# A change to a kernel

A Trainium2 kernel in Tile. Each change is traced through the code before it is run; then its result is given, and at the end why.

## The inputs

From the reference program:

~~~python
D_MODEL = 1024
BATCH = 1
SEQ = 512
DEPTH = 2
N_GROUPS = 4
GROUP_HEADS = 4
GROUP_WIDTH = D_MODEL // N_GROUPS
HEAD_DIM = GROUP_WIDTH // GROUP_HEADS
MIX_WIDTH = N_GROUPS * GROUP_WIDTH
CONV_WIDTH = 3
RWKV_DECAY_RANK = 64
RWKV_ICLR_RANK = 64
RWKV_GATE_RANK = 128
RWKV_GN_EPS = 64e-5
RET_CHUNK = 128
MLA_Q_RANK = 384
MLA_KV_RANK = 128
MLA_NOPE = 64
MLA_ROPE = 32
MLA_V = 64
ATTN_BLOCK = 128
D_FF = 2816
ROPE_BASE = 10000.0
NORM_EPS = 1e-6
MAX_POS_OFFSET = 4096
IN_SPLITS = (
    GROUP_WIDTH, GROUP_WIDTH, GROUP_WIDTH,
    GROUP_WIDTH, GROUP_WIDTH, GROUP_WIDTH,
    RWKV_DECAY_RANK, RWKV_DECAY_RANK,
    RWKV_ICLR_RANK, RWKV_ICLR_RANK,
    RWKV_GATE_RANK,
    GROUP_WIDTH, GROUP_WIDTH, GROUP_WIDTH, GROUP_WIDTH,
    MLA_Q_RANK, MLA_KV_RANK + MLA_ROPE,
)
IN_WIDTH = sum(IN_SPLITS)
kernel_name = 'hybrid_parallel_mixer_encoder'
~~~

The reference program's inputs, by name, type and shape:

~~~text
x: float32 [1, 512, 1024]
positions: int32 [1, 512]
ffn1_norm: float32 [2, 1024]
ffn1_w_gate: float32 [2, 1024, 2816]
ffn1_w_up: float32 [2, 1024, 2816]
ffn1_w_down: float32 [2, 2816, 1024]
mix_norm: float32 [2, 1024]
w_in: float32 [2, 1024, 3488]
w_out: float32 [2, 1024, 1024]
conv_w: float32 [2, 3, 256]
rwkv_w0_f: float32 [2, 256]
rwkv_w0_b: float32 [2, 256]
rwkv_w2_f: float32 [2, 64, 256]
rwkv_w2_b: float32 [2, 64, 256]
rwkv_a0_f: float32 [2, 256]
rwkv_a0_b: float32 [2, 256]
rwkv_a2_f: float32 [2, 64, 256]
rwkv_a2_b: float32 [2, 64, 256]
rwkv_g2: float32 [2, 128, 256]
rwkv_k_k: float32 [2, 256]
rwkv_k_a: float32 [2, 256]
rwkv_r_k: float32 [2, 4, 64]
rwkv_lnx_g: float32 [2, 256]
rwkv_lnx_b: float32 [2, 256]
ret_gn_g: float32 [2, 256]
mla_q_a_norm: float32 [2, 384]
mla_q_b: float32 [2, 384, 384]
mla_kv_a_norm: float32 [2, 128]
mla_kv_b: float32 [2, 128, 512]
ffn2_norm: float32 [2, 1024]
ffn2_w_gate: float32 [2, 1024, 2816]
ffn2_w_up: float32 [2, 1024, 2816]
ffn2_w_down: float32 [2, 2816, 1024]
final_norm: float32 [1024]
~~~

## The kernel

This version passes the check below. Parts that the changes do not touch are left out, as marked.

~~~python
import math
from contextlib import ExitStack
import numpy as np
import concourse.bass as bass
import concourse.tile as tile
from concourse import mybir
F32 = mybir.dt.float32
F32R = mybir.dt.float32r
I32 = mybir.dt.int32
AF = mybir.ActivationFunctionType
ALU = mybir.AluOpType
AX = mybir.AxisListType
P = 128
D = 1024
KD = D // P
T = 512
NT = T // P
L = 2
FF = 2816
NF = FF // P
HALF = NF // 2
W = 256
AHEAD = 4000
PIECE = 512
MLA_TAGS = (("mm", "mm", "mm"), ("mm", "mm", "mm"), ("b", "a", "mm"), ("b", "a", "mm"))
H = 4
N = 64
C = 64
NC = T // C
QR = 384
EPS = 1e-6
GN_EPS = 64e-5
C0 = math.exp(-0.5)
CX, CB, CC = 0, 256, 512
RR, RK, RV = 768, 1024, 1280
WD, AD, GD = 1536, 1664, 1792
TQ, TK, TV, TG = 1920, 2176, 2432, 2688
QA, CKV, KR = 2944, 3328, 3456
WOUT = [0, 1, 4, 5, 2, 3, 6, 7]
VEC = {}
# ... lines 41 to 54 left out
CON = {}
def _consts():
    p = np.arange(P)
    parts = []
    def add(name, a):
        a = np.asarray(a, np.float32).reshape(P, -1)
        CON[name] = (sum(x.shape[1] for x in parts), a.shape[1])
        parts.append(a)
    add("ident", np.eye(P))
    add("hm2", np.stack([p < 64, p >= 64], 1))
    add("ones", np.ones((P, 1)))
    s = np.zeros((P, P))
    for r in range(64):
        s[r, (r % 32)::32] = 1.0
    add("krsum", s)
    i64 = np.arange(64)
    row = (p % 64)[:, None]
    for par in range(2):
        f = [row <= i64, row < i64]
        b = [row >= i64, row > i64]
        add(f"gm{par}", np.concatenate((f + b[::-1]) if par == 0 else (f[::-1] + b), 1))
    add("nm", np.concatenate([row < i64, row > i64], 1))
    t = np.arange(T)
    add("sm", np.broadcast_to((t % C != 0), (P, T)))
    inv_r = (10000.0 ** (-np.arange(32) / 32)).astype(np.float32)
    inv_m = (10000.0 ** (-np.arange(16) / 16)).astype(np.float32)
    ir = inv_r[p % 32]
    im = inv_m[p % 16]
    one, zero = np.ones(P), np.zeros(P)
    sg_r = np.where(p % 64 < 32, -1.0, 1.0)
    add("rc", np.stack([ir, 0.25 * one, math.pi / 2 * one, one], 1))
    add("rs", np.stack([ir, zero, zero, sg_r], 1))
    is_cos = (p % 64) < 32
    sg_m = np.where(p % 32 < 16, -1.0, 1.0)
    add("mt", np.stack([im, np.where(is_cos, 0.25, 0.0), np.where(is_cos, math.pi / 2, 0.0),
                        np.where(is_cos, 1.0, sg_m)], 1))
    lg = np.log(1.0 - 2.0 ** (-5.0 - np.arange(H, dtype=np.float64)))
    kd = np.zeros((P, NT, H))
    for tt in range(NT):
        j = (tt % 2) * P + p
        e = (256 - j) if tt < 2 else j
        kd[:, tt, :] = np.exp(e[:, None] * lg[None])
    add("kd", kd)
    c = np.concatenate(parts, 1)
    big = []
    u = np.arange(384)
    for h in range(H):
        big.append(np.exp(lg[h] * np.abs(u[None] - 128 - p[:, None])))
    qd = np.zeros((P, 2, T))
    for j in range(2):
        for e in range(2):
            ex = np.where(t < 256, 256 - t, t - 256)
            qd[64 * e:64 * e + 64, j] = np.exp(ex * lg[2 * j + e])[None]
    big.append(qd.reshape(P, -1))
    return c.astype(np.float32), np.concatenate(big, 1).astype(np.float32)
_consts()
class K:
    NV, NFS = 19, 26
    def __init__(self, ctx, tc, I, out, dbg=None):
        self.ctx, self.tc, self.nc, self.I, self.out = ctx, tc, tc.nc, I, out
        self.dbg = dbg or {}
    def dump(self, name, ap):
        if name in self.dbg:
            self.nc.sync.dma_start(self.dbg[name], ap)
    def setup(self):
        tc, nc, I = self.tc, self.nc, self.I
        e = self.ctx.enter_context
        self.per = e(tc.tile_pool(name="per", bufs=1))
        self.ring = e(tc.tile_pool(name="ring", bufs=2))
        self.tmp = e(tc.tile_pool(name="tmp", bufs=2))
        self.psp = e(tc.tile_pool(name="ps", bufs=2, space=bass.MemoryType.PSUM))
        self.dr = e(tc.tile_pool(name="dr", bufs=2, space=bass.MemoryType.DRAM))
        per = self.per
        self.vec = per.tile([P, _vec_layout()], F32, name="vec")
        nc.sync.dma_start(self.vec, I["vec"])
        warm = self.tmp.tile([P, 1], F32, name="warm", bufs=1)
        nc.vector.memset(warm, 0.0)
        nc.scalar.activation(warm, warm, AF.Copy, scale=1.0)
        self.x = [self.ft(f"x{d}") for d in range(KD)]
        first = self.ring.tile([P, 2048], F32, name="w_raw", tag="w_raw", bufs=2)
        self.first = first
        for d in range(KD):
            nc.sync.dma_start(self.x[d], I["xT"][:, d, :])
            if d in (0, 3):
                q = 512 * (d // 3)
                nc.sync.dma_start(first[:, q:q + 512], I["gu1"][0, 0][:, q:q + 512])
        nc.sync.dma_start(first[:, 1024:2048], I["gu1"][0, 0][:, 1024:2048])
        self.con_t = per.tile([P, I["con"].shape[1]], F32, name="con_t")
        nc.sync.dma_start(self.con_t, I["con"])
        self.rc = per.tile([P, T], F32, name="rc")
        self.rs = per.tile([P, T], F32, name="rs")
        self.mt = per.tile([P, T], F32, name="mt")
    def vt(self, name, shape=(P, 2, T), dt=F32):
        return self.per.tile(list(shape), dt, name=name, tag="v", bufs=self.NV)
    def ft(self, name, shape=(P, T), dt=F32):
        return self.per.tile(list(shape), dt, name=name, tag="f", bufs=self.NFS)
    def ht(self, name, shape=(P, 2, T), dt=F32):
        return self.per.tile(list(shape), dt, name=name, tag="h", bufs=KD)
    def ps(self, name, tag, shape=(P, T)):
        return self.psp.tile(list(shape), F32, name=name, tag=tag, bufs={"mm": 3, "a": 2, "b": 3}[tag])
    def con(self, name):
        a, n = CON[name]
        return self.con_t[:, a:a + n]
    def v(self, name, l, j=0):
        c = VEC[(name, l)] + j
        return self.vec[:, c:c + 1]
    def rope_tables(self):
        nc, V, A = self.nc, self.nc.vector, self.nc.scalar
        M = 1.5 * 2.0 ** 23
# ... lines 164 to 170 left out
        for key, dst in (("rc", self.rc), ("rs", self.rs), ("mt", self.mt)):
# ... lines 172 to 181 left out
            V.tensor_scalar(ang, ang, -lim, None, ALU.max)
            A.activation(dst, ang, AF.Sin, scale=col(3))
    def rsqrt(self, out, ss, n, scale, eps, who="r", op=ALU.add):
        V = self.nc.vector
        v = self.tmp.tile([P, 16], F32, name="rq_v", tag="rq_v" + who)[:, :n]
        t = self.tmp.tile([P, 16], F32, name="rq_t", tag="rq_t" + who)[:, :n]
        r = self.tmp.tile([P, 16], F32, name="rq_r", tag="rq_r" + who)[:, :n]
        V.tensor_scalar(v, ss, scale, eps, ALU.mult, op)
        V.tensor_scalar(r.bitcast(I32), v.bitcast(I32), 1, None, ALU.logical_shift_right)
        V.tensor_scalar(r.bitcast(I32), r.bitcast(I32), -1.0, float(0x5f3759df), ALU.mult, ALU.add)
        for i in range(3):
            V.tensor_tensor(t, r, r, ALU.mult)
            V.scalar_tensor_tensor(t, t, -0.5, v, ALU.mult, ALU.mult)
            V.scalar_tensor_tensor(out if i == 2 else r, t, 1.5, r, ALU.add, ALU.mult)
    def bcast(self, ps, nat):
        for tt in range(NT):
            m = self.nc.tensor.matmul(ps[:, P * tt:P * tt + P], nat[:, tt:tt + 1].to_broadcast([P, P]),
                                      self.con("ident"), start=True, stop=True)
        return m
    def bcast2(self, ps, src, t):
        nc = self.nc
        nc.vector.tensor_copy(t.rearrange("p (t h n) -> p t h n", t=NT, h=2),
                              src.unsqueeze(3).to_broadcast([P, NT, 2, N]))
        for tt in range(NT):
            nc.tensor.transpose(ps[:, P * tt:P * tt + P], t[:, P * tt:P * tt + P], self.con("ident"))
    def norm_part(self, d, gain, l, square=True):
        nc, V, A = self.nc, self.nc.vector, self.nc.scalar
        x = self.x[d]
# ... lines 210 to 212 left out
        if gain == "final_norm":
            self.norm_square(d, True)
            o = self.ft("o")
            A.activation(o, x, AF.Copy, scale=self.v(gain, 0, d))
            self.xo.append(o)
            return
        hl = self.ht(f"xg{d}", dt=F32R)
        g = self.v(gain, l, d)
        A.activation(hl[:, 0], x, AF.Copy, scale=g)
        V.scalar_tensor_tensor(hl[:, 1], x, g, hl[:, 0].bitcast(F32), ALU.mult, ALU.subtract)
        self.xh.append(hl[:, 0])
        self.xl.append(hl[:, 1])
        if square:
            self.norm_square(d)
    def norm_square(self, d, last=False):
        nc, A, x = self.nc, self.nc.scalar, self.x[d]
        if d == 0:
            A.activation(self.acc, x, AF.Square)
        else:
            self.sq = self.ft("sq")
            A.activation(self.sq, x, AF.Square)
            if d < KD - 1 or not last:
                nc.gpsimd.tensor_tensor(self.acc, self.acc, self.sq, ALU.add)
    def norm_sum(self, last=False):
# ... lines 237 to 239 left out
        for i, a in enumerate((acc, self.sq)[:1 + last]):
            for tt in range(NT):
                c = NT * i + tt
                m = nc.tensor.matmul(ps[:, c:c + 1], a[:, P * tt:P * tt + P], self.con("ones"), start=True, stop=True)
        rn = self.tmp.tile([P, NT], F32, name="rn", tag="rn")
        ss = ps[:, 0:NT]
        if last:
            ss = self.tmp.tile([P, NT], F32, name="ss", tag="m_s2", bufs=1)
# ... lines 248 to 252 left out
    def norm_spread(self, last=False):
        nc, V = self.nc, self.nc.vector
        pb = self.ps("pb", "a")
        m = self.bcast(pb, self.rn)
        rb = self.tmp.tile([P, T], F32, name="rb", tag="rb", bufs=1)
        (nc.scalar.copy if last else V.tensor_copy)(rb, pb)
        self.rb, self.pb = rb, pb
        return m
    def split(self, raw, n, piece=1024):
        hi = self.ring.tile([P, 1024], F32R, name="w_hi", tag="w_hi", bufs=2)[:, :n]
        lo = self.ring.tile([P, 1024], F32R, name="w_lo", tag="w_lo", bufs=2)[:, :n]
        with self.tc.high_priority(offset=AHEAD):
            for a in range(0, n, piece):
                s = slice(a, min(a + piece, n))
                self.split_hi = self.nc.scalar.copy(hi[:, s], raw[:, s])
                self.nc.vector.tensor_tensor(lo[:, s], raw[:, s], hi[:, s].bitcast(F32), ALU.subtract)
        return hi, lo
    def load(self, src, n):
        raw = self.ring.tile([P, 2048], F32, name="w_raw", tag="w_raw", bufs=2)[:, :n]
        self.nc.sync.dma_start(raw, src)
        return raw
    def mm3(self, ps, hi, lo, xh, xl, start, stop):
        T_ = self.nc.tensor
        T_.matmul(ps, hi, xh, start=start, stop=False)
        T_.matmul(ps, hi, xl, start=False, stop=False)
        T_.matmul(ps, lo, xh, start=False, stop=stop)
    def ffn(self, l, which, then, between=None):
        nc, V, A = self.nc, self.nc.vector, self.nc.scalar
        wgu, wdn = self.I[f"gu{which}"], self.I[f"dn{which}"]
        for half in range(2):
            gh, gl = [], []
            for f in range(HALF):
# ... lines 285 to 290 left out
                for o, ps in ((0, pg), (1, pu)):
                    hi, lo = self.split(raw[:, 1024 * o:1024 * o + 1024], 1024, 512 if begin else 1024)
                    if begin and o == 1:
                        with self.tc.issue_after(self.split_hi.ins):
# ... lines 295 to 307 left out
                V.tensor_tensor(g, pu, s, ALU.mult)
                hl = self.vt(f"g{f}", dt=F32R)
                A.copy(hl[:, 0], g)
                V.tensor_tensor(hl[:, 1], g, hl[:, 0].bitcast(F32), ALU.subtract)
# ... lines 312 to 329 left out
WIN = {}
WIN_COLS = []
def _win_layout():
    for name, start, n in (("wd", WD, 1), ("ad", AD, 1), ("k", RK, 2), ("r", RR, 2), ("gd", GD, 1), ("kr", None, 1),
                           ("ckv", CKV, 1), ("qa", QA, 3), ("cc", CC, 2), ("cx", CX, 2), ("cb", CB, 2),
                           ("tq", TQ, 2), ("tk", TK, 2), ("tg", TG, 2)):
        WIN[name] = (len(WIN_COLS), n)
        for i in range(n):
            if start is None:
                kr = np.arange(KR, KR + 32)
                sw = np.concatenate([kr[16:], kr[:16]])
                WIN_COLS.append(np.concatenate([kr, sw, kr, sw]))
            else:
                WIN_COLS.append(np.arange(start + P * i, start + P * i + P))
_win_layout()
class Mixers:
    def __init__(self, k, l):
        self.k, self.l = k, l
        self.nc, self.tc = k.nc, k.tc
    def run(self):
        k, l, nc = self.k, self.l, self.nc
        self.xs = xs = k.dr.tile([P, KD, T], F32, name="xs")
# ... lines 352 to 364 left out
        for j in range(2):
            self.y_split(j, self.yc[j], k.vt(f"ys{j}", dt=F32R))
        self.retention()
        self.rwkv_norm()
# ... lines 369 to 374 left out
    def x_back(self):
        k = self.k
        for d in range(0, KD, 2):
            t = k.vt("x2")
            for i in range(2):
                k.x[d + i] = t[:, i]
                self.nc.sync.dma_start(k.x[d + i], self.xs[:, d + i])
# ... lines 382 to 397 left out
    def proj_nat(self, idx, dst):
# ... lines 399 to 401 left out
        mm = self.nc.tensor.matmul
        for tt in range(NT):
            ps = k.ps("pn", "mm")[:, 0:W]
            sl = slice(P * tt, P * tt + P)
            for d in range(KD):
                hi, lo = pieces[d // 4]
                q = slice(256 * (d % 4), 256 * (d % 4) + 256)
                mm(ps, k.xh[d][:, sl], hi[:, q], start=d == 0, stop=False)
                mm(ps, k.xh[d][:, sl], lo[:, q], start=False, stop=False)
                mm(ps, k.xl[d][:, sl], hi[:, q], start=False, stop=d == KD - 1)
            self.nc.vector.tensor_scalar(dst(tt), ps, self.rn[:, tt:tt + 1], None, ALU.mult)
    def y_split(self, i, y, hl):
        self.nc.scalar.copy(hl[:, 0], y)
        self.nc.vector.tensor_tensor(hl[:, 1], y, hl[:, 0].bitcast(F32), ALU.subtract)
        self.y[i] = hl
    def w_out(self, span, then=None):
        k, l, nc = self.k, self.l, self.nc
        for d in range(KD):
            a, b = span(d)
            raw = k.load(k.I["wo"][l, d][:, P * a:P * b], P * (b - a))
            hi, lo = k.split(raw, P * (b - a))
            ps = k.ps("po", "b" if then is None else "mm")
            for n in range(b - a):
                y = self.y[WOUT[a + n]]
# ... lines 426 to 429 left out
    def conv(self):
        k, l, nc, V = self.k, self.l, self.nc, self.nc.vector
        G = nc.gpsimd
# ... lines 433 to 454 left out
    def retention_in(self):
        k, l, nc, V, A, G = self.k, self.l, self.nc, self.nc.vector, self.nc.scalar, self.nc.gpsimd
        def roped(name, j, scale):
            ps = self.proj(name, j)
            t = k.ft("ro_t")
# ... lines 460 to 466 left out
            V.tensor_tensor(t, t, sw, ALU.add)
            if scale is not None:
                V.tensor_scalar(t, t, scale, None, ALU.mult)
            return t
        self.rq = [roped("tq", j, None) for j in range(2)]
# ... lines 472 to 483 left out
    def retention(self):
        k, l, nc, V, A, G = self.k, self.l, self.nc, self.nc.vector, self.nc.scalar, self.nc.gpsimd
        mm = nc.tensor.matmul
# ... lines 487 to 489 left out
        for j in range(2):
            big = k.ring.tile([P, 2048], F32, name="ret_big", tag="w_raw", bufs=2)
# ... lines 492 to 514 left out
            for e in range(2):
                h = 2 * j + e
                r = slice(64 * e, 64 * e + 64)
                for c in range(2):
                    i = slice(256 * c, 256 * c + 256)
                    ms = k.ft("ret_ms")
                    ps = k.ps("ret_ps", "mm")
                    for s in range(2):
                        jt = 2 * c + s
                        mm(ps[:, 256 * s:256 * s + 256], kk[j][r, P * jt:P * jt + P], q[j][r, i], start=True, stop=True)
                    for s in range(2):
                        V.tensor_tensor(ms[:, 256 * s:256 * s + 256], ps[:, 256 * s:256 * s + 256],
                                        toe[e][:, 128 - 128 * s:384 - 128 * s], ALU.mult)
                    mm(po[r, i], st[r, N * (1 - c):N * (1 - c) + N], qd[r, i], start=True, stop=False)
                    for s in range(2):
                        jt = 2 * c + s
                        mm(po[r, i], vv(jt)[:, N * h:N * h + N], ms[:, 256 * s:256 * s + 256],
                           start=False, stop=s == 1)
            o, sq = k.ft("ret_o"), k.ft("ret_sq")
            V.tensor_tensor(o, po, self.rg[j], ALU.mult)
# ... lines 535 to 537 left out
    def retention_end(self):
        k, l, nc, V, A, G = self.k, self.l, self.nc, self.nc.vector, self.nc.scalar, self.nc.gpsimd
        mm = nc.tensor.matmul
        outs = self.ret
        sp = k.ps("ret_ss", "mm")
        for j, (_, sq) in enumerate(outs):
            for tt in range(NT):
                c = 8 * j + 2 * tt
                mm(sp[:, c:c + 2], sq[:, P * tt:P * tt + P], k.con("hm2"), start=True, stop=True)
        r = k.tmp.tile([P, 16], F32, name="r8", tag="r8", bufs=1)
        k.rsqrt(r, sp[:, 0:16], 16, 1.0 / N, EPS, "f")
        for j, (o, sq) in enumerate(outs):
# ... lines 550 to 552 left out
            k.dump(f"yret{j}_{l}", o)
            self.y_split(4 + j, o, k.vt(f"ys{4 + j}", dt=F32R))
    def latents(self):
        k, l, nc, V, A, G = self.k, self.l, self.nc, self.nc.vector, self.nc.scalar, self.nc.gpsimd
        mm = nc.tensor.matmul
# ... lines 558 to 561 left out
        def latent(name, n):
            ts, acc = [], None
            for i in range(n):
                ps = self.proj(name, i)
                t = k.ft("m_lat")
                V.tensor_scalar(t, ps, k.v("qa_norm" if name == "qa" else "kv_norm", l, i), None, ALU.mult)
                sq = k.ft("m_sq")
                A.activation(sq, ps, AF.Square)
# ... lines 570 to 575 left out
        pk = k.ps("m_pk", "mm")
        mm(pk, k.con("krsum")[0:64], kr[0:64], start=True, stop=True)
        self.krr = k.ft("m_krr")
        A.copy(self.krr, pk)
    def latents_end(self):
        k, l, nc, V, A, G = self.k, self.l, self.nc, self.nc.vector, self.nc.scalar, self.nc.gpsimd
        mm = nc.tensor.matmul
        def latent(name, n):
            ts, acc = self.lat[name]
            sp = k.ps("m_ss", "mm")
            for tt in range(NT):
                mm(sp[:, tt:tt + 1], acc[:, P * tt:P * tt + P], k.con("ones"), start=True, stop=True)
            ss = k.tmp.tile([P, NT], F32, name="m_s2", tag="m_s2", bufs=1)
            V.tensor_tensor(ss, sp[:, 0:NT], self.rn, ALU.mult)
            V.tensor_tensor(ss, ss, self.rn, ALU.mult)
            f = k.tmp.tile([P, NT], F32, name=f"m_f{name}", bufs=1)
            k.rsqrt(f, ss, NT, 1.0 / (P * n), EPS, "f")
            V.tensor_tensor(f, f, self.rn, ALU.mult)
            return ts, f
# ... lines 595 to 600 left out
    def mla_in(self):
        k, l, nc, V, A = self.k, self.l, self.nc, self.nc.vector, self.nc.scalar
        mm = nc.tensor.matmul
# ... lines 604 to 606 left out
        for i in range(3):
            nc.sync.dma_start(wq[i], k.I["qb"][l, i])
        self.mv = v = k.ht("m_v", shape=(P, NT, W))
        for t in range(2):
            pv = k.ps("m_pv", "mm")
            for s in range(2):
                tt = 2 * t + s
                mm(pv[:, W * s:W * s + W], ckv[:, P * tt:P * tt + P], wkv[:, 256:512], start=True, stop=True)
            A.copy(v[:, 2 * t:2 * t + 2].rearrange("p a b -> p (a b)"), pv)
        self.kT, self.qT = [], []
        for j in range(2):
            kT = k.ht("m_kT")
            pk = k.ps("m_pkn", "mm")
            mm(pk, wkv[:, P * j:P * j + P], ckv, start=True, stop=True)
            for e in range(2):
                r, o = slice(64 * e, 64 * e + 64), slice(64 - 64 * e, 128 - 64 * e)
                A.copy(kT[r, e], pk[r])
                V.tensor_copy(kT[o, e], self.krr[o])
            self.kT.append(kT)
        for h in range(H):
# ... lines 627 to 630 left out
            if e == 0:
                qT = k.ht("m_qT")
            r, o = slice(64 * e, 64 * e + 64), slice(64 - 64 * e, 128 - 64 * e)
            V.tensor_tensor(qT[o, e], pq[o], k.mt[o], ALU.mult)
            A.copy(qT[r, e], pq[r])
            self.qT.append(qT[:, e])
    def mla(self, j):
        k, l, nc, V, A = self.k, self.l, self.nc, self.nc.vector, self.nc.scalar
        mm = nc.tensor.matmul
        ident = k.con("ident")
        fq, v = self.fq, self.mv
        for h in (2 * j, 2 * j + 1):
# ... lines 643 to 648 left out
            for qt in range(NT):
                sl = slice(P * qt, P * qt + P)
                sc = k.ps("m_sc", tag[0])
                mm(sc, qT[:, sl], kT, start=True, stop=True)
                sm = k.tmp.tile([P, 4], F32, name="sm", tag="sm", bufs=3)
                V.tensor_reduce(sm[:, 0:1], sc, AX.X, ALU.max)
                V.tensor_scalar(sm[:, 1:2], sm[:, 0:1], fq[:, qt:qt + 1], -1.0, ALU.mult, ALU.mult)
                p = pp[qt // 2][:, qt % 2]
                A.activation(p, sc, AF.Exp, bias=sm[:, 1:2], scale=fq[:, qt:qt + 1], accum_out=sm[:, 2:3])
                V.reciprocal(sm[:, 3:4], sm[:, 2:3])
                V.tensor_scalar(p, p, sm[:, 3:4], None, ALU.mult)
            pT = [k.ft("m_pT") for _ in range(NT)]
            for kt in range(NT):
                pt = k.ps("m_ptp", tag[1])
                for qt in range(NT):
                    nc.tensor.transpose(pt[:, P * qt:P * qt + P], pp[qt // 2][:, qt % 2, P * kt:P * kt + P], ident)
                (A.copy if kt % 2 else V.tensor_copy)(pT[kt], pt)
            po = k.ps("m_po", tag[2])
            r = slice(64 * e, 64 * e + 64)
            for kt in range(NT):
                mm(po[r], v[:, kt, N * h:N * h + N], pT[kt], start=kt == 0, stop=kt == NT - 1)
            (A.copy if e else V.tensor_copy)(y[r], po[r])
            if e:
                k.dump(f"ymla{j}_{l}", y)
                self.y_split(6 + j, y, k.vt(f"ys{6 + j}", dt=F32R))
    def rwkv_in(self):
        k, l, nc, V, A, G = self.k, self.l, self.nc, self.nc.vector, self.nc.scalar, self.nc.gpsimd
        mm = nc.tensor.matmul
        c4 = lambda ap: ap.rearrange("p (a b t) -> p a b t", b=2, t=C)
        KQ = self.KQ = {(d, j): k.vt(f"KQ{d}{j}", shape=(P, 4, 4, C)) for d in range(2) for j in range(2)}
        KB = self.KB = {(d, j): k.vt(f"KB{d}{j}", shape=(P, 4, 4, C)) for d in range(2) for j in range(2)}
        own = lambda t: t[:, :, 0::3, :]
        oth = lambda t: t[:, :, 1:3, :]
        Pd = self.Pd = k.tmp.tile([P, 2, 2, NC], F32, name="Pd", bufs=1)
        lr = k.vt("wd_ad")
        wd, ad = lr[:, 0], lr[:, 1]
        pw = self.proj("wd", 0)
        pa = self.proj("ad", 0, k.norm_sum, 0)
        kt, rt = k.vt("rk_k"), k.vt("rk_r")
        pk = self.proj("k", 0, k.norm_spread, 2)
        self.rn, self.rb = k.rn, k.rb
# ... lines 690 to 692 left out
        for name, t in (("k", kt), ("r", rt)):
            for j in range(2):
                ps = self.proj(name, j) if pk is None else pk
                pk = None
                V.tensor_tensor(t[:, j], ps, self.rb, ALU.mult)
        w2 = k.ft("w2")
        nc.sync.dma_start(w2, k.I["w2a2"][l])
        ka1 = k.tmp.tile([P, 2], F32, name="ka1", tag="ka1", bufs=1)
# ... lines 701 to 703 left out
        for d in range(2):
            fb = "fb"[d]
            row = slice(64 * d, 64 * d + 64)
            sg, a = k.vt("sg"), k.vt("a")
            for j in range(2):
                ps = k.ps("ps_w", "b")
                mm(ps, w2[row, P * j:P * j + P], wd[row], start=True, stop=True)
                A.activation(sg[:, j], ps, AF.Sigmoid, bias=k.v("w0_" + fb, l, j))
                ps = k.ps("ps_a", "a")
                mm(ps, w2[row, W + P * j:W + P * j + P], ad[row], start=True, stop=True)
                A.activation(a[:, j], ps, AF.Sigmoid, bias=k.v("a0_" + fb, l, j))
            sig.append((sg, a))
        sp = k.ps("kk_ss", "a")
        sq = k.vt("kk_sq")
        for j in range(2):
            A.activation(sq[:, j], kt[:, j], AF.Square, scale=k.v("k_k", l, j))
            for tt in range(NT):
                o = 4 * tt + 2 * j
                mm(sp[:, o:o + 2], sq[:, j, P * tt:P * tt + P], k.con("hm2"), start=True, stop=True)
        r = k.tmp.tile([P, 16], F32, name="kk_r", tag="kk_r", bufs=1)
        k.rsqrt(r, sp[:, 0:16], 16, 1.0, 1e-24, op=ALU.max)
        kkn = k.vt("kkn")
        for j in range(2):
            pb = k.ps("kk_pb", "ba"[j])
            k.bcast2(pb, r.rearrange("p (t h) -> p t h", h=H)[:, :, 2 * j:2 * j + 2], sq[:, j])
            V.scalar_tensor_tensor(kkn[:, j], kt[:, j], k.v("k_k", l, j), pb, ALU.mult, ALU.mult)
        self.vn2 = [k.ft("vn", shape=(P, 2, W)) for _ in range(2)]
        self.vn = lambda tt: self.vn2[tt in (0, 3)][:, tt // 2]
        self.proj_nat(0, self.vn)
        ps = self.proj("gd", 0)
        gd, g2 = k.ft("gd"), k.ft("g2", shape=(P, W))
        nc.sync.dma_start(g2, k.I["g2"][l])
        V.tensor_tensor(gd, ps, self.rb, ALU.mult)
        A.activation(gd, gd, AF.Sigmoid)
        self.gn2 = [k.ft("gn", shape=(P, 2, W)) for _ in range(2)]
        self.gn = lambda tt: self.gn2[tt in (0, 3)][:, tt // 2]
        for tt in range(NT):
            ps = k.ps("ps_g", "a")
            mm(ps[:, 0:W], gd[:, P * tt:P * tt + P], g2, start=True, stop=True)
            A.copy(self.gn(tt), ps[:, 0:W])
        ksum = None
        for d in range(2):
            sg, a = sig[d]
            X = k.vt("X")
            m = k.con("sm")[:, 1:T]
            for j in range(2):
                if d == 0:
                    G.memset(X[:, j, T - 1:T], 0.0)
                    V.tensor_tensor_scan(X[:, j, 0:T - 1][:, ::-1], sg[:, j, 1:T][:, ::-1], m, 0.0, ALU.add, ALU.mult)
                else:
                    G.memset(X[:, j, 0:1], 0.0)
                    V.tensor_tensor_scan(X[:, j, 1:T], sg[:, j, 0:T - 1], m, 0.0, ALU.add, ALU.mult)
            G.tensor_tensor(sg, sg, X, ALU.add)
            A.activation(Pd[:, d], sg[:, :, (0 if d == 0 else C - 1)::C], AF.Exp, scale=-C0)
            E2 = k.vt("E2")
            A.activation(E2, X, AF.Exp, scale=-C0)
            A.activation(X, X, AF.Exp, scale=C0)
            A.activation(sg, sg, AF.Exp, scale=C0)
            kd = k.vt("kdir")
            for j in range(2):
                V.tensor_scalar(kd[:, j], a[:, j], k.v("k_a", l, j), ka1[:, j:j + 1], ALU.mult, ALU.add)
# ... lines 765 to 771 left out
            if d == 0:
                ksum = kd
            else:
                G.tensor_tensor(ksum, ksum, kd, ALU.add)
        self.rt, self.ksum = rt, ksum
    def rwkv_inverse(self):
        k, l, nc, V, A, G = self.k, self.l, self.nc, self.nc.vector, self.nc.scalar, self.nc.gpsimd
        mm = nc.tensor.matmul
        KQ, KB = self.KQ, self.KB
        NR = self.NR = [k.vt(f"NR{d}", shape=(P, 16, C)) for d in range(2)]
        nm = k.con("nm").rearrange("p (d c) -> p d c", d=2)
        for d in range(2):
            for e in range(2):
                r = slice(64 * e, 64 * e + 64)
                ps = k.ps("psN", "ba"[e], (P, 4, 2, C))
                for i in range(4):
                    for q in range(2):
                        b = 2 - q
                        for j in range(2):
                            mm(ps[64 * q:64 * q + 64, i, j, :], KB[d, j][r, i, b, :], KQ[d, j][r, i, b, :],
                               start=True, stop=True)
                V.tensor_tensor(NR[d].rearrange("p (i j e) c -> p e i j c", j=2, e=2)[:, e], ps,
                                nm[:, d:d + 1].unsqueeze(2).to_broadcast([P, 4, 2, C]), ALU.mult)
        s1 = k.dr.tile([P, 1024], F32, name="s1")
        s2 = k.dr.tile([P, 1024], F32, name="s2")
        s3 = k.dr.tile([P, 1024], F32, name="s3")
        blk = lambda s, d, q, b: s.rearrange("(d u q b) (s t) -> d q b s u t", d=2, q=2, b=2, t=32)[d, q, b]
        rows = lambda q, b: slice(64 * q + 32 * b, 64 * q + 32 * b + 32)
        Nb, Lb = k.vt("Nb", shape=(P, 1024)), k.vt("Lb", shape=(P, 1024))
        for d in (1, 0):
            for q in range(2):
                for b in range(2):
                    nc.sync.dma_start(blk(s1, d, q, b), NR[d][rows(q, b), :, 32 * b:32 * b + 32])
            if d == 1:
                nc.sync.dma_start(Lb[64:128], s1[64:128])
                A.copy(Nb[64:128], Lb[64:128, ::-1])
            else:
                nc.sync.dma_start(Nb[0:64], s1[0:64])
        Rb = k.vt("Rb", shape=(P, 32, 32))
        Rf = Rb.rearrange("p a b -> p (a b)")
        G.memset(Rb, 0.0)
        G.memset(Rf[:, 0:1024:33], 1.0)
        N3 = Nb.rearrange("p (a b) -> p a b", b=32)
        tmpR = k.vt("tmpR", shape=(P, 1024))
        for t in range(31, 0, -1):
            n = 32 - t
            tm = tmpR[:, 0:t * n].rearrange("p (a b) -> p a b", b=n)
            V.tensor_tensor(tm, N3[:, 0:t, t:t + 1].to_broadcast([P, t, n]),
                            Rb[:, t:t + 1, t:].to_broadcast([P, t, n]), ALU.mult)
            V.tensor_tensor(Rb[:, 0:t, t:], Rb[:, 0:t, t:], tm, ALU.subtract)
        V.tensor_copy(Lb[64:128, ::-1], Rf[64:128])
# ... lines 823 to 825 left out
        nc.sync.dma_start(s3, tmpR)
        ry = k.vt("RT_Y1", shape=(P, 2, 16, 32))
        RT, Y1 = ry[:, 0], ry[:, 1]
        for q in range(2):
            for b in range(2):
                for d in range(2):
                    nc.sync.dma_start(NR[d][rows(q, b), :, 32 * b:32 * b + 32], blk(s2, d, q, b))
                nc.sync.dma_start(RT[rows(q, b)], blk(s3, b, q, b))
        ps = k.ps("psY", "b", (P, 16, 32))
        for q in range(2):
            for d in range(2):
                ra, rb = rows(q, d), rows(q, 1 - d)
                for u in range(16):
                    mm(ps[rb, u, :], NR[d][ra, u, 32 * (1 - d):32 * (1 - d) + 32], RT[ra, u, :], start=True, stop=True,
                       tile_position=(ra.start, rb.start))
        V.tensor_copy(Y1, ps)
        ps = k.ps("psR", "a", (P, 16, 32))
        for q in range(2):
            for d in range(2):
                ra, rb = rows(q, d), rows(q, 1 - d)
                for u in range(16):
                    mm(ps[ra, u, :], Y1[rb, u, :], NR[d][rb, u, 32 * (1 - d):32 * (1 - d) + 32], start=True, stop=True,
                       tile_position=(rb.start, ra.start))
        for q in range(2):
            for d in range(2):
                ra = rows(q, d)
                o = NR[d][ra, :, 32 * (1 - d):32 * (1 - d) + 32]
                if q:
                    V.tensor_scalar(o, ps[ra], -1.0, None, ALU.mult)
                else:
                    A.activation(o, ps[ra], AF.Copy, scale=-1.0)
    def rwkv_bonus(self):
        k, l, nc, V, A = self.k, self.l, self.nc, self.nc.vector, self.nc.scalar
        mm = nc.tensor.matmul
        rt, ksum = self.rt, self.ksum
        sp = k.ps("bo_ps", "a")
        for j in range(2):
            V.scalar_tensor_tensor(rt[:, j], rt[:, j], k.v("r_k", l, j), ksum[:, j], ALU.mult, ALU.mult)
            for tt in range(NT):
                o = 4 * tt + 2 * j
                mm(sp[:, o:o + 2], rt[:, j, P * tt:P * tt + P], k.con("hm2"), start=True, stop=True)
        self.bon = k.tmp.tile([P, 16], F32, name="bon", bufs=1)
        A.copy(self.bon, sp[:, 0:16])
    def rwkv_chain(self):
        k, l, nc, V, A, G = self.k, self.l, self.nc, self.nc.vector, self.nc.scalar, self.nc.gpsimd
        mm = nc.tensor.matmul
        ident = k.con("ident")
        KQ, KB, NR, Pd, vn = self.KQ, self.KB, self.NR, self.Pd, self.vn
        Yn = k.vt("Yn", shape=(P, NT, W))
        seen = set()
        Sd = [None, None]
        SD = k.vt("Sd", shape=(P, 2, 2, 2, P))
        G.memset(SD, 0.0)
        for i in range(NC):
            if i == 4:
                with self.tc.issue_after(last.ins):
                    self.rwkv_bonus()
            cs = (i, NC - 1 - i)
            kb = lambda d, j: KB[d, j][:, cs[d] // 2, 2 * (cs[d] % 2):2 * (cs[d] % 2) + 2, :].rearrange("p s t -> p (s t)")
            kq = lambda d, j: KQ[d, j][:, cs[d] // 2, 2 * (cs[d] % 2):2 * (cs[d] % 2) + 2, :].rearrange("p s t -> p (s t)")
            Gm = k.vt("Gm", shape=(P, 2, 2, 2, P))
            gm = k.con(f"gm{i % 2}").rearrange("p (d c) -> p d c", d=2).unsqueeze(2).to_broadcast([P, 2, 2, P])
            for e in range(2):
                r = slice(64 * e, 64 * e + 64)
                pg = k.ps("psG", "a", (P, 2, 2, P))
                for d in range(2):
                    for j in range(2):
                        mm(pg[:, d, j], kb(d, j)[r], kq(d, j)[r], start=True, stop=True)
                V.tensor_tensor(Gm[:, e], pg, gm, ALU.mult)
            for d in range(2):
                c = cs[d]
                c_next = c + 1 if d == 0 else c - 1
                par, ip = c % 2, c // 2
                hv = sv = slice(64 * par, 64 * par + 64)
                hu = su = slice(64 - 64 * par, 128 - 64 * par)
                wk = k.vt(f"ch{d}", shape=(P, 4, W))
                VU, Zs = wk[:, 0], wk[:, 1]
                G.tensor_copy(VU[hv], vn(ip)[hv])
                bank = k.ps(f"zy{d}", "b")
                zy = bank[:, 0:W]
                if i > 0:
                    for j in range(2):
                        mm(zy[:, P * j:P * j + P], kq(d, j), Sd[d][:, j], start=j == 0, stop=False)
                for h in range(H):
                    o = slice(N * h, N * h + N)
                    mm(zy[hu, o], Gm[hv, h % 2, d, h // 2, su], VU[hv, o], start=i == 0 and h == 0, stop=h == H - 1)
                (V.tensor_copy if d == 0 else A.copy)(Zs[hu], zy[hu])
                for h in range(H):
                    o = slice(N * h, N * h + N)
                    mm(zy[hu, o], NR[d][hu, 4 * ip + h, :], Zs[hu, o], start=True, stop=True)
                if d == 0:
                    V.tensor_scalar(VU[hu], zy[hu], -1.0, None, ALU.mult)
                else:
                    A.activation(VU[hu], zy[hu], AF.Copy, scale=-1.0)
                if i < NC - 1:
                    pt = k.ps("psT", "a")
                    for j in range(2):
                        nc.tensor.transpose(pt[:, P * j:P * j + P], kb(d, j), ident)
                    Kn = wk[:, 2]
                    A.copy(Kn, pt[:, 0:W])
                    PS = wk[:, 3].rearrange("p (j c) -> p j c", j=2)
                    pS = bank[:, W:2 * W].rearrange("p (j c) -> p j c", j=2)
                    for j in range(2):
                        mm(pS[:, j], Kn[:, P * j:P * j + P], VU[:, P * j:P * j + P], start=i == 0,
                           stop=True, skip_group_check=True)
                    Sn = SD[:, d, i % 2]
                    if i > 0:
                        G.tensor_tensor(PS, Sd[d], Pd[:, d, :, c_next:c_next + 1].to_broadcast([P, 2, P]), ALU.mult)
                    for j in range(2):
                        for e in range(2):
                            r = slice(64 * e, 64 * e + 64)
                            pc = Pd[r, d, j, c_next:c_next + 1]
                            if i == 0:
                                V.tensor_scalar(Sn[r, j, r], pS[r, j, r], pc, None, ALU.mult)
                            else:
                                V.scalar_tensor_tensor(Sn[r, j, r], pS[r, j, r], pc, PS[r, j, r], ALU.mult, ALU.add)
                    Sd[d] = Sn
                for h in range(H):
                    o = slice(N * h, N * h + N)
                    last = mm(zy[hv, o], Gm[:, h % 2, d, h // 2, sv], VU[:, o], start=i == 0 and h == 0,
                              stop=h == H - 1)
                if c in seen:
                    V.tensor_tensor(Yn[hv, ip], zy[hv], Yn[hv, ip], ALU.add)
                else:
                    (V.tensor_copy if d == 0 else A.copy)(Yn[hv, ip], zy[hv])
                    seen.add(c)
        self.Yn = Yn
    def rwkv_norm(self):
        k, l, nc, V, A, G = self.k, self.l, self.nc, self.nc.vector, self.nc.scalar, self.nc.gpsimd
        Yn, self.yn = self.Yn, []
        lg = k.vt("lg", shape=(P, 2, W))
        nc.sync.dma_start(lg, k.I["lnx"][l:l + 1].partition_broadcast(P)[:, 0])
        hn = lambda ap: ap.rearrange("p t (h n) -> p t h n", h=H)
        bc = lambda ap: ap.rearrange("p (t h) -> p t h", h=H).unsqueeze(3).to_broadcast([P, 2, H, N])
        row = lambda ap: ap.unsqueeze(1).to_broadcast([P, 2, W])
        for g, (t0, step) in enumerate(((1, 1), (0, 3))):
            tts = slice(t0, t0 + step + 1, step)
            yt = Yn[:, tts]
            st = k.tmp.tile([P, 24], F32, name="gn_st", tag="gn_st")
            s3 = lambda i: st[:, 8 * i:8 * i + 8]
            wk, wk2 = k.vt("gn_wk", shape=(P, 2, 2, W)), k.vt("gn_wk2", shape=(P, 2, 2, W))
            yc, sq, bv = wk[:, 0], wk[:, 1], wk2[:, 0]
            G.tensor_tensor(hn(bv), hn(self.vn2[g]), self.bon.rearrange("p (t h) -> p t h", h=H)[:, tts].unsqueeze(3)
                            .to_broadcast([P, 2, H, N]), ALU.mult)
            G.tensor_tensor(bv, bv, row(lg[:, 1]), ALU.add)
            V.tensor_reduce(s3(0).rearrange("p (t h) -> p t h", h=H), hn(yt), AX.X, ALU.add)
            V.tensor_scalar(s3(0), s3(0), 1.0 / N, None, ALU.mult)
            V.tensor_tensor(hn(yc), hn(yt), bc(s3(0)), ALU.subtract)
            A.activation(sq, yc, AF.Square)
            V.tensor_reduce(s3(1).rearrange("p (t h) -> p t h", h=H), hn(sq), AX.X, ALU.add)
            G.tensor_tensor(yc, yc, row(lg[:, 0]), ALU.mult)
            k.rsqrt(s3(2), s3(1), 8, 1.0 / N, GN_EPS)
            V.tensor_tensor(hn(yc), hn(yc), bc(s3(2)), ALU.mult)
            V.tensor_tensor(yc, yc, bv, ALU.add)
            V.tensor_tensor(yc, yc, self.gn2[g], ALU.mult)
            self.yn.append((yc, t0, step))
    def rwkv_out(self):
        k, l, nc = self.k, self.l, self.nc
        ident = k.con("ident")
        py = [k.ps(f"py{j}", "mm") for j in range(2)]
        for yc, t0, step in self.yn:
            for n in range(2):
                o = P * (t0 + n * step)
                for j in range(2):
                    nc.tensor.transpose(py[j][:, o:o + P], yc[:, n, P * j:P * j + P], ident)
        for j in range(2):
            k.dump(f"yrwkv{j}_{l}", py[j])
            self.y_split(2 + j, py[j], k.vt(f"yw{j}", dt=F32R))
def body(tc, I, out, dbg=None, layers=L):
    with ExitStack() as ctx:
        k = K(ctx, tc, I, out, dbg)
        k.setup()
        for d in range(KD):
            k.norm_part(d, "ffn1_norm", 0, square=False)
        for l in range(layers):
            k.ffn(l, 1, ("mix_norm", l), between=k.rope_tables if l == 0 else None)
            Mixers(k, l).run()
            k.ffn(l, 2, ("ffn1_norm", l + 1) if l < layers - 1 else ("final_norm", 0))
        k.norm_sum(last=True)
        k.norm_spread(last=True)
        for d in range(KD):
            if d in (2, 5):
                k.nc.gpsimd.tensor_tensor(k.x[d], k.xo[d], k.rb, ALU.mult)
            else:
                k.nc.vector.tensor_tensor(k.x[d], k.xo[d], k.pb, ALU.mult)
            k.nc.sync.dma_start(out[:, d, :], k.x[d])
def pack(i):
    a = {k: np.asarray(v) for k, v in i.items()}
    vec = np.zeros((P, _vec_layout()), np.float32)
    def put(name, l, v):
        v = v.reshape(-1, P).T
        c = VEC[(name, l)]
        vec[:, c:c + v.shape[1]] = v
    for l in range(L):
        for n in ("ffn1_norm", "mix_norm", "ffn2_norm"):
# ... lines 1021 to 1027 left out
    put("final_norm", 0, a["final_norm"])
    con, big = _consts()
    def ktile(w):
        return w.reshape(w.shape[:-2] + (w.shape[-2] // P, P, w.shape[-1])).swapaxes(-3, -2)
    r = {"xT": ktile(a["x"][0].T), "pos": a["positions"].reshape(1, T), "vec": vec, "con": con, "big": big}
    for f in (1, 2):
        gu = np.stack([a[f"ffn{f}_w_gate"], a[f"ffn{f}_w_up"]], 1)
# ... lines 1035 to 1050 left out
    for h in range(H):
        nope = np.arange(96 * h, 96 * h + 64)
        ro = np.arange(96 * h + 64, 96 * h + 96)
        sw = np.concatenate([ro[16:], ro[:16]])
        qc += [nope, ro, sw] if h % 2 == 0 else [ro, sw, nope]
    r["qb"] = a["mla_q_b"][:, :, np.concatenate(qc)].reshape(L, 3, P, T)
    kv = a["mla_kv_b"].reshape(L, P, H, 2, N)
    r["kvb"] = kv.transpose(0, 1, 3, 2, 4).reshape(L, P, T)
    return {k: np.ascontiguousarray(v) for k, v in r.items()}
def kernel(**inputs):
    import concourse.bacc as bacc
    from concourse.bass_utils import run_bass_kernel_spmd
    arrays = pack(inputs)
    nc = bacc.Bacc("TRN2", target_bir_lowering=False, num_devices=1)
    I = {k: nc.dram_tensor(k, v.shape, mybir.dt.from_np(v.dtype), kind="ExternalInput").ap()
         for k, v in arrays.items()}
    out = nc.dram_tensor("out", (P, KD, T), F32, kind="ExternalOutput").ap()
    with tile.TileContext(nc, schedule_with_timeline_sim=True) as tc:
        body(tc, I, out)
    r = run_bass_kernel_spmd(nc, [arrays], core_ids=[0])
# ... lines 1071 to 1073 left out
~~~

## The check

Each version is built for the chip and then run in the instruction-level simulator with its race detector on. The run must end, and the outputs must be finite and agree with the reference within bounds. A version can fail by a data race, a semaphore race, a deadlock, NaN or inf, wrong values, a read of memory that it has not written, or a refusal by the build. The simulator fills memory that was never written with NaN and refuses most reads of bytes that still belong to an earlier tile. Tile gives a tile its slot at its first write; tiles of one tag take their slots in the order in which the code first writes them, while other ready work may be reordered; a deadlock over slots is found when the kernel is built.

## Change 1, to the kernel above

~~~diff
--- before.py
+++ after.py
@@ -874,8 +874,7 @@
         Yn = k.vt("Yn", shape=(P, NT, W))
         seen = set()
         Sd = [None, None]
-        SD = k.vt("Sd", shape=(P, 2, 2, 2, P))
-        G.memset(SD, 0.0)
+        SD = k.vt("Sd", shape=(P, 2, 2, 2, N))
         for i in range(NC):
             if i == 4:
                 with self.tc.issue_after(last.ins):
@@ -904,8 +903,9 @@
                 bank = k.ps(f"zy{d}", "b")
                 zy = bank[:, 0:W]
                 if i > 0:
-                    for j in range(2):
-                        mm(zy[:, P * j:P * j + P], kq(d, j), Sd[d][:, j], start=j == 0, stop=False)
+                    for h in range(H):
+                        r = slice(64 * (h % 2), 64 * (h % 2) + 64)
+                        mm(zy[:, N * h:N * h + N], kq(d, h // 2)[r], Sd[d][r, h // 2], start=h == 0, stop=False)
                 for h in range(H):
                     o = slice(N * h, N * h + N)
                     mm(zy[hu, o], Gm[hv, h % 2, d, h // 2, su], VU[hv, o], start=i == 0 and h == 0, stop=h == H - 1)
@@ -923,22 +923,19 @@
                         nc.tensor.transpose(pt[:, P * j:P * j + P], kb(d, j), ident)
                     Kn = wk[:, 2]
                     A.copy(Kn, pt[:, 0:W])
-                    PS = wk[:, 3].rearrange("p (j c) -> p j c", j=2)
-                    pS = bank[:, W:2 * W].rearrange("p (j c) -> p j c", j=2)
-                    for j in range(2):
-                        mm(pS[:, j], Kn[:, P * j:P * j + P], VU[:, P * j:P * j + P], start=i == 0,
-                           stop=True, skip_group_check=True)
+                    pS = bank[:, W:W + 2 * N].rearrange("p (j c) -> p j c", j=2)
+                    for h in range(H):
+                        o = slice(N * h, N * h + N)
+                        r = slice(64 * (h % 2), 64 * (h % 2) + 64)
+                        mm(pS[r, h // 2], Kn[:, o], VU[:, o], start=i == 0, stop=True, skip_group_check=True)
                     Sn = SD[:, d, i % 2]
-                    if i > 0:
-                        G.tensor_tensor(PS, Sd[d], Pd[:, d, :, c_next:c_next + 1].to_broadcast([P, 2, P]), ALU.mult)
-                    for j in range(2):
-                        for e in range(2):
-                            r = slice(64 * e, 64 * e + 64)
-                            pc = Pd[r, d, j, c_next:c_next + 1]
-                            if i == 0:
-                                V.tensor_scalar(Sn[r, j, r], pS[r, j, r], pc, None, ALU.mult)
-                            else:
-                                V.scalar_tensor_tensor(Sn[r, j, r], pS[r, j, r], pc, PS[r, j, r], ALU.mult, ALU.add)
+                    pc = Pd[:, d, :, c_next:c_next + 1].to_broadcast([P, 2, N])
+                    if i == 0:
+                        V.tensor_tensor(Sn, pS, pc, ALU.mult)
+                    else:
+                        t = wk[:, 3, 0:2 * N].rearrange("p (j c) -> p j c", j=2)
+                        V.tensor_tensor(t, pS, Sd[d], ALU.add)
+                        V.tensor_tensor(Sn, t, pc, ALU.mult)
                     Sd[d] = Sn
                 for h in range(H):
                     o = slice(N * h, N * h + N)
~~~

### Trace

1. The diff, hunk by hunk.
 - Hunk 1: `SD` shrinks from `(P, 2, 2, 2, P)` to `(P, 2, 2, 2, N)` and loses its GpSimd memset. It keeps tag "v".
 - Hunk 2: the state term of `zy` goes from two matmuls over 128 rows, indexed by `j`, to four matmuls over 64 rows, indexed by head `h`. All four write `bank[:, 0:W]`, tag "b".
 - Hunk 3a: `pS` narrows from 256 to 128 columns of the same bank. It is written by four matmuls with 64 output partitions each.
 - Hunk 3b: the GpSimd product `PS` and the eight small Vector operations per step go. One Vector operation (i = 0) or two (i > 0) over `[P, 2, N]` replace them. `t` takes part of `wk[:, 3]`.

2. Hunk 1: is any part of `SD` read before it is written? `Sn = SD[:, d, i % 2]` has shape `[P, 2, 64]`. At i = 0 `V.tensor_tensor(Sn, pS, pc, ALU.mult)` writes all of it, and then `Sd[d] = Sn`. At i = 1 the reads are of `SD[:, d, 0]` and the write is to `SD[:, d, 1]`. At i = 7 the block `if i < NC - 1` is skipped, and the read is of slot 0, written at i = 6. The memset existed for off-diagonal zeros, which the new form never reads. First writes under tag "v" move from the memset to i = 0's Vector operation, which comes after `Gm`, `ch0` and `ch1` in part. The slot is smaller data in a shared slot size, so no space grows. Is the later first write dangerous for slots? `Yn` is also first written late in i = 0, and `SD` needs one slot as before. The printed lines form no cycle: for d = 0, i = 0, `SD`'s write depends on `pS`, which depends on `wk` and `Gm`, and nothing among these waits for `SD`. The exact count of live "v" tiles cannot be formed because some lines are left out.

3. Hunk 3a, shapes and indices. For h = 3, `o` = 192:256, `r` = 64:128, and `h // 2` = 1. `Kn[:, o]` is `[128, 64]` and `VU[:, o]` is `[128, 64]`, so the output is `[64, 64]` at `pS[64:128, 1]`. `Kn` columns are 128j + 64e + n, which is N·h with h = 2j + e. This is the diagonal block that the old code picked by `pS[r, j, r]`. All four blocks together cover `[P, 2, N]`, so the later full read finds every byte written.

4. Hunk 3a, flags. At i = 0 each head has `start=True`. h = 0 clears bits in quadrants 0 and 1; h = 1 does so in 2 and 3; h = 2 clears 0 and 1 again but leaves h = 0's data. None of these blocks is added to afterwards, so nothing is lost. The `zy[hu]` values at i = 0 were already complete. At i > 0 `start=False` must meet clear bits in columns 256:384. The state matmul at h = 0 has `start=True` over 128 output partitions, which clears the whole bank in all four quadrants. The later NR matmuls set only bits below column 256. The four `pS` matmuls therefore overwrite. They use all 128 rows, and differ only in column tile (0 or 64), writing different quadrants; the Trainium skill's PSUM page allows different column tiles in one bank on disjoint partitions.

5. Hunk 3b, arithmetic and operands. The old update was pS·pc + S·pc; the new one is (pS + S)·pc, equal up to rounding. `pc` is `Pd[:, d, :, c_next:c_next + 1]`, `[P, 2, 1]` spread to `[P, 2, 64]`. The first operation takes one PSUM input and one SBUF input, and the second takes two SBUF inputs that both start at partition 0. `t` lies in `wk[:, 3, 0:128]`, which nothing else uses now. The Vector read-after-write on `t` is a dependency Tile tracks. With GpSimd's `PS` removed, the wait on GpSimd goes, and so does its only reader. These operands are legal.

6. Hunk 2, values. For h = 1, `r` = 64:128: `kq(d, 0)[r]` is `[64, 128]`, `Sd[d][r, 0]` is `[64, 64]`, and the output is `zy[:, 64:128]`. The old block-diagonal product gives this same result, so the arithmetic is right. On flags, h = 0 clears the bank, and h = 1..3 with `start=False` write columns whose bits are clear, provided the writes land in order.

7. Hunk 2, concurrency. Do these four matmuls run one after another? At i = 1, d = 0:
 - h = 0: operands at partitions 0:64, row tile 0, output `bank[0:128, 0:64]`.
 - h = 1: operands at partitions 64:128, row tile 64, output `bank[0:128, 64:128]`.
 - h = 2: row tile 0, output columns 128:192.
 - h = 3: row tile 64, output columns 192:256.
 The row tile follows from the operands' start partition. The two row tiles occupy disjoint rows of the array, and the Trainium skill's tensor engine page says that such matmuls run concurrently, starting a few ns apart. All four outputs lie in the one 2 KiB bank and in all four quadrants. The Trainium skill's PSUM page states that different row tiles may not access one bank at the same time, that software must keep them apart, and that two such writes into one bank × quadrant raise the collision error at four or more fp32 columns. Here each has 64 columns.

8. Does anything order h = 0 before h = 1? No instruction of another engine stands between them, since the loop holds only `mm(...)`. They touch disjoint columns, and Tile gives two TensorE instructions queue order only, which is not enough across row tiles. `zy` is one PSUM tile, so both row tiles share it. No `issue_after` or wait applies; queue order leaves the two in flight together. The fault is met at the first trip with i > 0, that is i = 1, for d = 0, and recurs at every later trip.

9. Does the rest of the kernel already contain this, which would argue that it is tolerated? In `rwkv_inverse`, `ps = k.ps("psN", "ba"[e], ...)` gives each row half its own bank. `pg` in the chain is a fresh tile per `e`. In "psY" and "psR" each row tile writes a quadrant of its own. In `retention`, `po[r, i]` from `st[r]` writes only its own half. `Gm[hv]` then `NR[hu]` write the same `zy[hu]`, but the copy into `Zs` stands between them and orders them. No printed line of the old version lets two row tiles write the same bank × quadrant unordered, so step 7's case is new.

10. A second instance at the boundary: h = 3 uses rows 64:128, and the following `Gm[hv]` matmul uses rows `hv`. With i = 1, d = 0, c = 1, `hv` is 64:128, the same row tile. At i = 2, c = 2, `hv` is 0:64, a different row tile writing `zy[64:128]` in the same bank. There the overlap is also an accumulation into columns that h = 3 may still be writing. `VU[hv]` can be ready early, so nothing printed orders that pair either.

11. Weighing. State storage, indices, accumulation flags and Vector operands all close. The unordered writes of row tiles 0 and 64 into one bank and the same quadrants, at i = 1 and after, do not close. Correct arithmetic in simulated order would leave values finite and near the reference, so the first report is expected to be the race detector's, on a PSUM conflict between adjacent state matmuls. The remaining doubt is whether the detector models two row tiles as concurrent.

Verdict before the run: it fails with a data race (chance of passing: 17 in 100).

### Result

The version failed with a data race.

~~~text
PsumBankConflict: PSUM bank conflict (core 0): PE WRITE(zy0_3442) and the earlier PE WRITE(zy0_3442) both use PSUM bank 4, partitions 0-31, and nothing orders them: the earlier instruction is PE instruction #2466 and engine PE is only synchronized with PE instructions through #2457. PSUM collision: two Tensor Engine matmuls from different row tiles (stationary operands at SBUF partitions 0 and 64, tiling mode 64x128) write the same PSUM bank quadrant (partitions 0-127 and 0-127) without ordering. The PE array runs different row tiles of one tiling mode concurrently; on trn2 this is NRT error 1004 (PSUM_COLLISION) at 4 or more fp32 columns per matmul and silently wrong sums at 1-2 columns.
Prior Instruction I-3443 :  PE Matmult out=[dt.float32@zy0_3442_set:[[512, 128], [1, 64]]] in=[dt.float32@Sd_3359_set:[[512, 64], [1, 64]], dt.float32@KQ00_2514_set+128:[[1024, 64], [1, 128]]] start_tensor_calc=True stop_tensor_calc=False tile_size=(64, 128) tile_position=(0, 0) 
Current Instruction I-3444 :  PE Matmult out=[dt.float32@zy0_3442_set+64:[[512, 128], [1, 64]]] in=[dt.float32@Sd_3359_set+32768:[[512, 64], [1, 64]], dt.float32@KQ00_2514_set+65664:[[1024, 64], [1, 128]]] start_tensor_calc=False stop_tensor_calc=False tile_size=(64, 128) tile_position=(64, 0) 
~~~

## Trying a fix

Steps 7 and 8: I-3443 (h = 0) and I-3444 (h = 1) write `zy0` in bank 4 from row tiles 0 and 64, unordered. The state product needs all 128 rows, hence zeros beside each head's block; the narrow `pS` and GpSimd-free update can stay.

~~~diff
--- before.py
+++ after.py
@@ -875,5 +875,6 @@
         seen = set()
         Sd = [None, None]
-        SD = k.vt("Sd", shape=(P, 2, 2, 2, N))
+        SD = k.vt("Sd", shape=(P, 2, 2, 2, P))
+        G.memset(SD, 0.0)
         for i in range(NC):
             if i == 4:
@@ -904,7 +905,6 @@
                 zy = bank[:, 0:W]
                 if i > 0:
-                    for h in range(H):
-                        r = slice(64 * (h % 2), 64 * (h % 2) + 64)
-                        mm(zy[:, N * h:N * h + N], kq(d, h // 2)[r], Sd[d][r, h // 2], start=h == 0, stop=False)
+                    for j in range(2):
+                        mm(zy[:, P * j:P * j + P], kq(d, j), Sd[d][:, j], start=j == 0, stop=False)
                 for h in range(H):
                     o = slice(N * h, N * h + N)
@@ -930,11 +930,13 @@
                         mm(pS[r, h // 2], Kn[:, o], VU[:, o], start=i == 0, stop=True, skip_group_check=True)
                     Sn = SD[:, d, i % 2]
-                    pc = Pd[:, d, :, c_next:c_next + 1].to_broadcast([P, 2, N])
-                    if i == 0:
-                        V.tensor_tensor(Sn, pS, pc, ALU.mult)
-                    else:
-                        t = wk[:, 3, 0:2 * N].rearrange("p (j c) -> p j c", j=2)
-                        V.tensor_tensor(t, pS, Sd[d], ALU.add)
-                        V.tensor_tensor(Sn, t, pc, ALU.mult)
+                    t = wk[:, 3, 0:2 * N].rearrange("p (j c) -> p j c", j=2)
+                    for e in range(2):
+                        r = slice(64 * e, 64 * e + 64)
+                        pc = Pd[r, d, :, c_next:c_next + 1].to_broadcast([64, 2, N])
+                        if i == 0:
+                            V.tensor_tensor(Sn[r, :, r], pS[r], pc, ALU.mult)
+                        else:
+                            V.tensor_tensor(t[r], pS[r], Sd[d][r, :, r], ALU.add)
+                            V.tensor_tensor(Sn[r, :, r], t[r], pc, ALU.mult)
                     Sd[d] = Sn
                 for h in range(H):
~~~

Both state matmuls use 128 rows again, so no pair of row tiles meets in the bank, and the pair of step 10 goes too. The memset keeps every off-diagonal block zero. `SD` still takes one "v" slot, first written where the passing kernel wrote it. The narrow `pS` matmuls differ only in column tile. The remaining risk is a second fault in those matmuls, which the first report stopped short of. Chance of passing: 88 in 100.

The patched version passed the check.

The run confirms a cure, at the price of hunks 1 and 2; the patched version was not run on a chip. Narrow `pS` and the missing GpSimd product stay, but for i > 0 four Vector operations remain per direction. "needs all 128 rows": separate banks or ordering would do. "no pair of row tiles meets": `Gm[hv]` and `NR[hu]` do, ordered by `Zs`. "differ only in column tile": h = 0 and 2 share one.

## Why change 1 failed

The rule is in the Trainium skill's PSUM page: two row tiles of one tiling mode must not write one bank and quadrant unordered, and disjoint columns do not help. The passing kernel was protected by full-height operands, `kq(d, j)` against `Sd[d][:, j]`, over a block-diagonal state zeroed by `G.memset(SD, 0.0)`.

A run on a chip would meet this fault: each head's 64 fp32 columns exceed the four at which the page reports error 1004.

The trace in hindsight. Steps 7 and 8 decided it and name the reported pair, h = 0 and h = 1 at i = 1, d = 0. The result settles step 11's doubt about the detector.

Step 1's "eight small Vector operations per step" counts both directions, while its "One Vector operation (i = 0) or two (i > 0)" counts one. Per direction there are four (two `j` by two `e`), which change 1 replaced by one or two.

Step 2's "`ch1` in part" is false: d = 0 writes `SD` before d = 1 first writes `ch1`.

Step 4's "differ only in column tile (0 or 64), writing different quadrants" is false for h = 0 and 2, and for h = 1 and 3: each pair shares a column tile and its quadrants and differs in columns. All four use 128 rows, so they are not different row tiles, and queue order is enough.

Step 10's "columns that h = 3 may still be writing" is false for "the following" matmul: that is head 0, columns 0:64, against 192:256. Its stationary operand is 64 by 64, not 64 by 128, so the one-mode rule does not settle the pair; no run tested it. The patched version has no 64-row state matmul, so that pair is gone.

To carry over. When a full-height matmul is split into partition halves of its operands, check which PSUM bank and quadrants the halves write: two row tiles of one tiling mode need separate banks or quadrants, or an ordering between them, even when their columns are disjoint.
